# A change to a kernel

A Trainium2 kernel in raw Bass. Each change is traced through the code before it is run; then its result is given, and at the end why.

## The inputs

From the reference program:

~~~python
D_MODEL = 2048
BATCH = 1
SEQ = 256
DEPTH = 1
DEC_BATCH = 8
DEC_SEQ = 8
PAST_LEN = 256
PAGE_SIZE = 128
HEAD_DIM = 128
NSA_HEADS = 8
NSA_KV_HEADS = 2
NSA_GROUP = NSA_HEADS // NSA_KV_HEADS
CMP_LEN = 32
CMP_STRIDE = 16
SEL_BLOCK = 64
SEL_TOP_N = 16
WINDOW = 512
FORCE_BONUS = 1.0e4
MOBA_HEADS = 4
MOBA_BLOCK = 256
MOBA_TOP_K = 3
MEM_HEADS = 4
N_MEM = 256
NSA_Q_BLOCK = 64
MOBA_Q_BLOCK = 32
NSA_WIDTH = NSA_HEADS * HEAD_DIM
NSA_KV_WIDTH = NSA_KV_HEADS * HEAD_DIM
MOBA_WIDTH = MOBA_HEADS * HEAD_DIM
MEM_WIDTH = MEM_HEADS * HEAD_DIM
N_BRANCH = 3
IN_SPLITS = (NSA_WIDTH, 2 * NSA_KV_WIDTH, 2 * NSA_KV_WIDTH, 2 * NSA_KV_WIDTH, 3 * NSA_HEADS, NSA_WIDTH,
             MOBA_WIDTH, 2 * MOBA_WIDTH, MOBA_WIDTH, MEM_WIDTH, MEM_WIDTH, N_BRANCH * D_MODEL)
IN_WIDTH = sum(IN_SPLITS)
RMS_EPS = 1e-6
NEG_INF = -1e30
kernel_name = 'hybrid_nsa_moba_memory_step'
_drawn_inputs = setup_inputs
def setup_inputs(seed: int = 0) -> dict:
    key = jax.random.key(seed)
    ks = jax.random.split(key, 24)
    f32 = jnp.float32
    n_pages = PAST_LEN // PAGE_SIZE
    n_pool = (5 * DEC_BATCH * n_pages + 3) // 4
    win_rows = min(WINDOW, PAST_LEN)
    def nrm(k, shape, scale):
        return jax.random.normal(k, shape, f32) * scale
    page_table = jax.random.permutation(ks[0], n_pool)[:DEC_BATCH * n_pages].reshape(DEC_BATCH, n_pages).astype(jnp.int32)
    return {
        'x_prompt': nrm(ks[1], (BATCH, SEQ, D_MODEL), 1.0),
        'x_sample': nrm(ks[2], (DEC_BATCH, DEC_SEQ, D_MODEL), 1.0),
        'cache_cmp_kv': nrm(ks[3], (DEPTH, n_pool, PAGE_SIZE, 2, NSA_KV_HEADS, HEAD_DIM), 1.0),
        'cache_sel_kv': nrm(ks[4], (DEPTH, n_pool, PAGE_SIZE, 2, NSA_KV_HEADS, HEAD_DIM), 1.0),
        'cache_moba_kv': nrm(ks[5], (DEPTH, n_pool, PAGE_SIZE, 2, MOBA_HEADS, HEAD_DIM), 1.0),
        'cache_win_kv': nrm(ks[6], (DEPTH, DEC_BATCH, win_rows, 2, NSA_KV_HEADS, HEAD_DIM), 1.0),
        'cache_mem_kv': nrm(ks[7], (DEPTH, DEC_BATCH, N_MEM, 2, MEM_HEADS, HEAD_DIM), 1.0),
        'page_table': page_table,
        'mem_prompt': nrm(ks[8], (BATCH, N_MEM, D_MODEL), 1.0),
        'norm_g': 1.0 + nrm(ks[9], (DEPTH, D_MODEL), 0.1),
        'w_in': nrm(ks[10], (DEPTH, D_MODEL, IN_WIDTH), D_MODEL ** -0.5),
        'phi_pos': nrm(ks[11], (DEPTH, 2, CMP_LEN, HEAD_DIM), 0.1),
        'phi_w1': nrm(ks[12], (DEPTH, 2, CMP_LEN, HEAD_DIM, HEAD_DIM), (CMP_LEN * HEAD_DIM) ** -0.5),
        'phi_w2': nrm(ks[13], (DEPTH, 2, HEAD_DIM, HEAD_DIM), HEAD_DIM ** -0.5),
        'mem_norm_g': 1.0 + nrm(ks[14], (DEPTH, D_MODEL), 0.1),
        'w_mem_kv': nrm(ks[15], (DEPTH, D_MODEL, 2 * MEM_WIDTH), D_MODEL ** -0.5),
        'w_br_nsa': nrm(ks[16], (DEPTH, NSA_WIDTH, D_MODEL), NSA_WIDTH ** -0.5),
        'w_br_moba': nrm(ks[17], (DEPTH, MOBA_WIDTH, D_MODEL), MOBA_WIDTH ** -0.5),
        'w_br_mem': nrm(ks[18], (DEPTH, MEM_WIDTH, D_MODEL), MEM_WIDTH ** -0.5),
        'w_out': nrm(ks[19], (DEPTH, D_MODEL, D_MODEL), D_MODEL ** -0.5),
        'final_norm_g': 1.0 + nrm(ks[20], (D_MODEL,), 0.1),
    }
def setup_inputs(seed=0):
    import zlib
    import numpy as np
    out = dict(_drawn_inputs(seed))
    spreads = {}
    factors = {'phi_pos': 5.805}
    for name, (base, spread) in spreads.items():
        noise = np.random.default_rng([zlib.crc32(name.encode()), seed]).standard_normal(out[name].shape)
        drawn = base * np.exp(spread * noise) if base else spread * noise
        out[name] = jnp.asarray(drawn.astype(out[name].dtype))
    for name, factor in factors.items():
        out[name] = (out[name] * factor).astype(out[name].dtype)
    return out
~~~

## The kernel

This version passes the check below. Parts that the changes do not touch are left out, as marked.

~~~python
import numpy as np
import concourse.bass as bass
from concourse import mybir
from contextlib import ExitStack
P = 128
D_MODEL, SEQ, DEC_BATCH, DEC_SEQ, PAST, PAGE = 2048, 256, 8, 8, 256, 128
HD, NSA_H, GROUPS, MOBA_H, MEM_H, N_MEM = 128, 8, 2, 4, 4, 256
REP = NSA_H // GROUPS
CMP_LEN, CMP_STRIDE = 32, 16
N_CMP = SEQ // CMP_STRIDE - 1
EPS = 1e-6
NEG = -1e30
KB = D_MODEL // P
N_SMP = DEC_BATCH * DEC_SEQ
TOK = SEQ + N_SMP
HEADS = NSA_H + MOBA_H + MEM_H
PAGES = PAST // PAGE
KEYS_S = PAST + DEC_SEQ
SEQS = DEC_BATCH + 1
# ... lines 20 to 26 left out
HALF = TOK // 2
# ... lines 28 to 34 left out
AX = mybir.AxisListType.X
class Chain:
    def __init__(self, eng, sem):
        self.eng, self.sem, self.n, self.reg, self.per, self.at = eng, sem, 0, None, 0, 0
    def loop(self, reg, per):
        self.reg, self.per, self.at = reg, per, 0
# ... lines 41 to 43 left out
        self.reg, self.at = None, 0
    def add(self, ins):
        self.at += 1
        ins.then_inc(self.sem, 1)
        return self.n + self.at if self.reg is None else self.reg * self.per + (self.n + self.at)
    def wait(self, mark):
        self.eng.wait_ge(self.sem, mark)
    def link(self, ins):
        self.wait(self.add(ins))
    def settle(self):
        self.n, self.at = self.n + self.at, 0
def build(nc, A):
    ctx = ExitStack()
    with ctx:
        def sem(name):
            return ctx.enter_context(nc.semaphore(name))
# ... lines 60 to 63 left out
        def at(name, shape, dt, offset):
            size = 4 * int(np.prod(shape[1:]))
            assert offset % 32 == 0 and offset + size <= LIMIT - 64, (name, offset, size)
            return nc.alloc_sbuf_tensor_at(name, shape, dt, offset=offset)
# ... lines 68 to 76 left out
        ident = fixed("ident", [P, P])
        ones = fixed("ones", [P, P])
        gains = fixed("gains", [P, 3, KB])
        w_phi2 = fixed("w_phi2", [P, 2, P])
        dist = fixed("dist", [P, 2 * SEQ])
        mask_cmp = fixed("mask_cmp", [P, 2, CMP_STRIDE])
# ... lines 83 to 90 left out
        nmx = fixed("nmx", [P, 8])
# ... lines 92 to 94 left out
        hid = fixed("hid", [P, 2, SEQS * GROUPS * N_CMP])
# ... lines 96 to 99 left out
        F = top[0]
        Z_, O_, Q_, K_, V_, G_ = F, F + 20480, F + 40960, F + 61440, F + 81920, F + 94208
# ... lines 102 to 106 left out
        m_sq = at("m_sq", [P, KB, N_MEM], f32, Z_)
        x_ss = at("x_ss", [P, TOK], f32, V_ + 2560)
        m_ss = at("m_ss", [P, N_MEM], f32, V_ + 3840)
        cmp_t = at("cmp_t", [P, 2, 2 * SEQS + 1, SEQ], f32, Z_)
# ... lines 111 to 114 left out
        c_lo = at("c_lo", [P, 2 * SEQS + 1, SEQ], f32r, Z_)
        c_lo_pos = at("c_lo_pos", [P, CMP_STRIDE, (2 * SEQS + 1) * CMP_STRIDE], f32r, Z_)
# ... lines 117 to 126 left out
        z_t = at("z_t", [P, HEADS, TOK], f32, Z_)
        o_t = at("o_t", [P, HEADS, TOK], f32, O_)
        g0_t = at("g0_t", [P, KB, TOK], f32, Q_)
        oz_hi = at("oz_hi", [P, HEADS, TOK], f32r, Z_)
# ... lines 131 to 135 left out
        p_win = fixed("p_win", [P, 384])
        p_x = fixed("p_x", [P, 2, SEQ])
        assert top[0] <= K_ + 4 * 4 * TOK
        top[0] = G_ + 4608
        pt_ab = fixed("pt_ab", [P, 2, 512])
# ... lines 141 to 147 stand in the diff
        top[0] = K_ + 5632
        kt_nsa = fixed("kt_nsa", [P, 4, KEYS_S])
        kt_moba = fixed("kt_moba", [P, 4, KEYS_S])
        kt_mem = fixed("kt_mem", [P, 4, N_MEM])
        assert top[0] <= V_
# ... lines 153 to 155 left out
        vs_moba = fixed("vs_moba", [P, 2, 4 * P])
        vs_mem = fixed("vs_mem", [P, 2, 4 * P])
# ... lines 158 to 163 left out
        ptb_mem = fixed("ptb_mem", [P, 2, P])
        assert top[0] <= G_ + 4608
        top[0] = G_ + 4608
        vs_new = fixed("vs_new", [P, 8 * P])
        ptb_nsa = fixed("ptb_nsa", [P, 3, P])
        ptb_moba = fixed("ptb_moba", [P, 2, P])
# ... lines 170 to 176 left out
        top[0] = Z_
# ... lines 178 to 184 left out
        bank = [ctx.enter_context(nc.psum_tensor(f"bank{n}", [P, 512], f32)) for n in range(8)]
        W, (S0, S1, S2, P0, P1, OB) = bank[:2], bank[2:]
        gate_dram = nc.dram_tensor("gate_scratch", [N_SMP, NG], f32, kind="Internal").ap()
        vc_dram = nc.dram_tensor("vc_scratch", [2 * DEC_BATCH * N_CMP, P], f32, kind="Internal").ap()
        vnew_dram = nc.dram_tensor("vnew_scratch", [N_SMP, 8 * P], f32, kind="Internal").ap()
        def two(name):
            return [sem(f"{name}{u}") for u in range(2)]
        raw_ready, hi_ready, lo_ready, mm_done, w_free = [two(n) for n in ("raw_ready", "hi_ready", "lo_ready", "mm_done", "w_free")]
        v_out, g12_rdy = two("v_out"), two("g12_rdy")
        m_in, next_in = [[sem(f"{name}{n}") for n in range(4)] for name in ("m_in", "next_in")]
        x_in, first_in, second_in = [[sem(f"{name}{n}") for n in range(len(HEAD))] for name in ("x_in", "first_in", "second_in")]
        first_gd = [sem(f"first_gd{n}") for n in range(len(HEAD))]
        v_raw_in = [sem(f"v_raw_in{n}") for n in range(4)]
        v_hi_rdy, v_lo_rdy = sem("v_hi_rdy"), sem("v_lo_rdy")
        (gains_in, ones_rdy, second_hi, second_lo, next_hi, next_lo, x_squared, m_squared, x_summed, m_summed, ss_done, rms_v, rms_r, hi_x, lo_x, hi_m, lo_m, gn_in, gn_rdy, gn_done, gn_copied,
         consts_in, g_turned, g_tanh, g_rows, pages_in, cmp_in, cmp_in2, c_hi_rdy, c_lo_rdy, c_half, mem_back, pos_in, own_cmp, hid_x, hid_e, hid_rdy, kc_done,
         kc_rdy, im_v, im_r, im_rdy, v_turned, v_rows_rdy, kv_out, gate_wr, gate_rd, vnew_wr, win_wr) = [sem(n) for n in (
             "gains_in ones_rdy second_hi second_lo next_hi next_lo x_squared m_squared x_summed m_summed ss_done rms_v rms_r hi_x lo_x hi_m lo_m gn_in gn_rdy gn_done gn_copied "
# ... lines 203 to 210 stand in the diff
                             "brow_ready brow_copied bo_ready bo_copied pad_zero new_zero pc_zero pb_zero bias_in").split()]
        (oz_rdy, oz_hi_rdy, oz_lo_rdy, mrg_rdy, mrg_hi_rdy, mrg_lo_rdy, y_in, y_sums, y_half, y_put, y_pres, y_squared, y_ssd, y_v, y_r, y_turned, y_inv, y_gained, y_rdy, y_wr) = [
            sem(n) for n in ("oz_rdy oz_hi_rdy oz_lo_rdy mrg_rdy mrg_hi_rdy mrg_lo_rdy y_in y_sums y_half y_put y_pres y_squared y_ssd y_v y_r "
                             "y_turned y_inv y_gained y_rdy y_wr").split()]
        dve_chain = sem("dve_chain")
        carrier = sem("carrier")
# ... lines 217 to 219 left out
        def positions(half):
            return slice(0, CMP_STRIDE) if half is None else slice(half * CMP_STRIDE // 2, (half + 1) * CMP_STRIDE // 2)
# ... lines 222 to 237 left out
        pb_cmp = pb[0:64, 288:288 + N_CMP]
# ... lines 239 to 249 left out
        def _(sp):
# ... lines 251 to 321 left out
            def load_values(b):
                for n in range(PAGES):
                    page = page_regs.pop((b, n))
                    sp.dma_start(vs_sel[:, n, :], A["sel_v"][bass.ds(page, 1)].rearrange("a p c -> p (a c)")).then_inc(vs_in, 16)
                    sp.dma_start(vs_moba[:, n, :], A["moba_v"][bass.ds(page, 1)].rearrange("a p c -> p (a c)")).then_inc(vs_in, 16)
                sp.dma_start(vs_win[:], A["win_v"][b].rearrange("n p c -> p n c")).then_inc(vs_in, 16)
                sp.dma_start(vs_mem[:], A["mem_v"][b].rearrange("n p c -> p n c")).then_inc(vs_in, 16)
                if b == 0:
                    sp.wait_ge(new_zero, 3)
                for rows, cols in ((slice(0, DEC_SEQ), slice(0, 4 * P)), (slice(P - DEC_SEQ, P), slice(4 * P, 8 * P))):
                    sp.dma_start(vs_new[rows, cols], vnew_dram[b * DEC_SEQ:(b + 1) * DEC_SEQ, cols]).then_inc(vs_in, 16)
                sp.dma_start(vs_new[32:32 + N_CMP, 0:2 * P].rearrange("n (g e) -> n g e", g=GROUPS),
                             vc_dram[2 * b * N_CMP:2 * (b + 1) * N_CMP, :].rearrange("(g n) e -> n g e", g=GROUPS)).then_inc(vs_in, 16)
            for i in range(NSA_H):
                weight_tile(1, J_Z + i + 1)
                if i == NSA_H - 1:
                    sp.wait_ge(o_ready, NSA_H)
# ... lines 339 to 345 left out
                if i == NSA_H - 2:
                    sp.wait_ge(s_ready, 3 * NSA_H)
                    sp.wait_ge(kv_out, 32)
                    sp.wait_ge(smp_saved, 2)
# ... lines 350 to 366 left out
        def _(pool):
# ... lines 368 to 404 left out
            nc.gpsimd.tensor_copy(q_smp[:].rearrange("p b h t -> p h b t"), q_t[:, :, SEQ:TOK].rearrange("p h (b t) -> p h b t", t=DEC_SEQ)).then_inc(smp_saved, 1)
            nc.gpsimd.tensor_copy(k_smp[:], kv_t[:, 4:12, SEQ:TOK]).then_inc(smp_saved, 1)
# ... lines 407 to 413 left out
            pool.wait_ge(s_ready, 3 * NSA_H)
            for b in range(DEC_BATCH):
# ... lines 416 to 420 left out
                nc.gpsimd.tensor_copy(qb_pad[:, 0:MOBA_H, 0:DEC_SEQ], q_smp[:, b, NSA_H:NSA_H + MOBA_H, :]).then_inc(b_staged, 1)
                nc.gpsimd.tensor_copy(qb_pad[:, MOBA_H:, DEC_SEQ:2 * DEC_SEQ], q_smp[:, b, NSA_H + MOBA_H:HEADS, :]).then_inc(b_staged, 1)
                if b == 0:
                    pool.wait_ge(o_ready, NSA_H)
                    nc.gpsimd.memset(vs_new[:], 0.0).then_inc(new_zero, 1)
                    nc.gpsimd.memset(ptb_moba[:], 0.0).then_inc(new_zero, 1)
                    nc.gpsimd.memset(ptb_mem[:], 0.0).then_inc(new_zero, 1)
# ... lines 428 to 435 left out
            with pool.Fori(0, KB // 2 - 1) as k:
                for u in range(2):
# ... lines 438 to 440 left out
                    nc.gpsimd.tensor_tensor(y_ss[:], y_ss[:], y_sq[:, u, :], ALU.add).then_inc(y_sums, 1)
            pool.wait_ge(win_wr, 16 * DEC_BATCH)
# ... lines 443 to 446 left out
        def _(act):
            def split_hi(u, j):
                act.wait_ge(raw_ready[u], j * 16 + 16)
                act.wait_ge(mm_done[u], j + 1)
                nc.scalar.activation(w_hi[:, u], raw[:, u], ACT.Copy).then_inc(hi_ready[u], 1)
# ... lines 452 to 467 left out
            def second_high(n):
                k0, k1 = HEAD[n]
                act.wait_ge(second_in[max(n, 1)], 16)
                nc.scalar.activation(w_hi[:, 1, k0:k1], raw[:, 1, k0:k1], ACT.Copy).then_inc(second_hi, 1)
            def next_high(n):
                act.wait_ge(next_in[n], 16)
                nc.scalar.activation(w_hi[:, 0, 4 * n:4 * n + 4], raw[:, 0, 4 * n:4 * n + 4], ACT.Copy).then_inc(next_hi, 1)
# ... lines 475 to 519 left out
            def turned_v(u, n, idx, m, new):
# ... lines 521 to 524 left out
                nc.scalar.activation(v_rows[:, :, bass.ds(idx * P, P)],
                                     tb[:, 0:256].rearrange("p (n d) -> p n d", n=2), ACT.Copy).then_inc(v_rows_rdy, 1)
# ... lines 527 to 536 left out
            for n in range(2):
                nc.scalar.activation(mem_rows[:, n, :], (S2, OB)[n][:], ACT.Copy, scale=st[:, 10 + n:11 + n]).then_inc(v_rows_rdy, 2)
# ... lines 539 to 545 left out
            def cmp_high(c, q0, q1, half=None):
                src, dst = raw_blocks(c, q0, q1, half), high_blocks(q0, q1, half)
                nc.scalar.activation(dst, src, ACT.Copy).then_inc(c_hi_rdy, 1)
# ... lines 549 to 552 left out
            act.wait_ge(cmp_in2, 16 * PAGES * 2 * (DEC_BATCH - FIRST_SEQS))
# ... lines 554 to 574 left out
            for n in range(4):
                act.wait_ge(v_raw_in[n], 16)
                nc.scalar.activation(w_hi[:, 1, 4 * n:4 * n + 4], raw[:, 1, 4 * n:4 * n + 4], ACT.Copy).then_inc(v_hi_rdy, 1)
            act.sem_inc(hi_ready[1], 1)
            act.wait_ge(vcs_ready, 1)
            nc.scalar.activation(vc_rows[0:DEC_BATCH * N_CMP].rearrange("p n e -> p (n e)"), S0[0:DEC_BATCH * N_CMP, 0:2 * P], ACT.Copy).then_inc(vcs_copied, 1)
            act.wait_ge(vcs_copied, 1)
            for n in range(2):
                act.dma_start(vc_dram[n * DEC_BATCH * N_CMP:(n + 1) * DEC_BATCH * N_CMP, :], vc_rows[0:DEC_BATCH * N_CMP, n, :]).then_inc(vcs_wr, 16)
# ... lines 584 to 586 left out
                for u in range(2):
                    turned_v(u, k * 2 + (4 + u), k * 2 + u, k * 2 + u, k * 2 + u)
            def softmax_rows(p, n, bias):
                nc.scalar.activation(p, p, ACT.Exp, bias=bias, accum_out=sums[:, n:n + 1]).then_inc(exp_done, 1)
            with act.Fori(0, 3) as k:
                value_pair(k)
# ... lines 593 to 599 stand in the diff
                act.wait_ge(max_rdy, i * 4 + 3)
                softmax_rows(p_win[:, 0:128], 4, nmx[:, 4:5])
                softmax_rows(p_win[:, 128:384], 5, nmx[:, 5:6])
                act.wait_ge(max_rdy, i * 4 + 4)
                for q in range(2):
                    softmax_rows(cross_rows(i, q), 6 + q, nmx[:, 6 + q:7 + q])
            def sample_exps(b):
                act.wait_ge(bmax_rdy, b * 2 + 1)
                nc.scalar.activation(pb_past, pb_past, ACT.Exp, bias=nmx[:, 0:1], accum_out=sums[:, 0:1]).then_inc(bexp_done, 1)
                nc.scalar.activation(pb_cmp, S0[0:64, 272:272 + N_CMP], ACT.Exp, bias=nmx[0:64, 1:2],
                                     accum_out=sums[0:64, 1:2]).then_inc(bexp_done, 1)
                act.wait_ge(bmax_rdy, b * 2 + 2)
                nc.scalar.activation(pb_x, pb_x, ACT.Exp, bias=nmx[:, 2:3], accum_out=sums[:, 2:3]).then_inc(bexp_done, 1)
            def z_tanh_tile(u, i):
                split_hi(u, i + (J_Z + 1))
                act.wait_ge(z_rdy, i * 2 + u + 1)
                if i + u:
                    act.wait_ge(z_done, i * 2 + u)
                nc.scalar.activation(z_tmp[:], z_t[:, i * 2 + u, :], ACT.Tanh, scale=0.5).then_inc(z_tanh, 1)
            prompt_exps(0)
            value_pair(3)
            for u in range(2):
# ... lines 622 to 628 stand in the diff
                nc.scalar.activation(o_t[:, i + NSA_H, 0:SEQ], OB[:, SEQ:2 * SEQ], ACT.Copy).then_inc(o_copied, 1)
                if i + 1 < NSA_H:
                    prompt_exps(i + 1)
                else:
                    sample_exps(0)
                z_tanh_tile(1, i)
            def gate0_tile(u, b):
                split_hi(u, b + (J_G0 + 1))
                act.wait_ge(w_free[u], b + (J_G0 + 2))
                nc.scalar.activation(g0_t[:, b * 2 + u, :], g0_t[:, b * 2 + u, :], ACT.Tanh, scale=0.5).then_inc(g0_rdy, 1)
            for b in range(DEC_BATCH):
                gate0_tile(0, b)
                if b + 1 < DEC_BATCH:
                    sample_exps(b + 1)
                act.wait_ge(bo_ready, b + 1)
                nc.scalar.activation(o_win[:], OB[:, 64:P], ACT.Copy).then_inc(bo_copied, 1)
                nc.scalar.activation(o_t[:, NSA_H:HEADS, SEQ + b * DEC_SEQ:SEQ + (b + 1) * DEC_SEQ].rearrange("p (q h) t -> p q h t", q=2),
                                     OB[:, P:2 * P].rearrange("p (h q t) -> p q h t", q=4, t=DEC_SEQ)[:, 0:2], ACT.Copy).then_inc(bo_copied, 1)
                gate0_tile(1, b)
            def oz_high(h0, h1):
                for h in range(h0, h1):
                    act.wait_ge(oz_rdy, h + 1)
                    nc.scalar.activation(oz_hi[:, h, :], oz[:, h % 2, :], ACT.Copy).then_inc(oz_hi_rdy, 1)
            oz_high(0, 4)
            for k in range(KB // 2):
# ... lines 654 to 660 left out
                for u in range(2):
                    split_hi(u, k * 3 + (J_MRG + 3))
                    act.wait_ge(mrg_rdy, k * 2 + u + 1)
                    nc.scalar.activation(mrg_hi[:, k * 2 + u, :], bt[:, 0, :], ACT.Copy).then_inc(mrg_hi_rdy, 1)
# ... lines 665 to 668 left out
            def gained_half(u, h):
                kb = KB - 2 + u
                act.wait_ge(y_put, 2 * h + u + 1)
                nc.scalar.activation(y_out[:, h, kb, :], y_t[:, kb, h * HALF:(h + 1) * HALF], ACT.Copy, scale=gains[:, 2, kb:kb + 1]).then_inc(y_gained, 1)
# ... lines 673 to 690 left out
        def _(dve):
            ch = Chain(dve, dve_chain)
# ... lines 693 to 702 left out
            def root_input(n, total, v_sem):
                nc.vector.tensor_scalar(rt[:, 0, 0:n], total, 1.0 / D_MODEL, EPS, ALU.mult, ALU.add).then_inc(v_sem, 1)
# ... lines 705 to 717 left out
            def key_tile(n, bk, j):
                dve.wait_ge(mm_done[n % 2], j + 2)
                nc.vector.tensor_tensor(kv_t[:, 4 + n, :], bk[:, 0:TOK], inv[:], ALU.mult).then_inc(w_free[n % 2], 1)
# ... lines 721 to 731 left out
            def add_quarter(sq, n, squared, summed):
                dve.wait_ge(squared, n + 1)
                nc.vector.tensor_tensor(sq[:, 0:4], sq[:, 0:4], sq[:, 4 * n:4 * n + 4], ALU.add).then_inc(summed, 1)
                dve.wait_ge(summed, n)
            def add_last(sq, total, summed):
                nc.vector.tensor_tensor(sq[:, 0:2], sq[:, 0:2], sq[:, 2:4], ALU.add).then_inc(summed, 1)
                dve.wait_ge(summed, 4)
                nc.vector.tensor_tensor(total, sq[:, 0, :], sq[:, 1, :], ALU.add).then_inc(summed, 1)
# ... lines 740 to 757 left out
            gained(w_gn[:], slice(0, KB), NGP).then_inc(gn_rdy, 1)
# ... lines 759 to 795 left out
            nc.vector.tensor_scalar(st[:, 8:10], P1[:, N_MEM:N_MEM + 2], 1.0 / D_MODEL, EPS, ALU.mult, ALU.add).then_inc(im_v, 1)
# ... lines 797 to 804 left out
            nc.vector.scalar_tensor_tensor(y, t, 1.5, y, ALU.add, ALU.mult).then_inc(im_rdy, 1)
            ch.settle()
            dve.wait_ge(g_tanh, 1)
            nc.vector.tensor_scalar(gate_rows[:], gate_rows[:], 0.5, 0.5, ALU.mult, ALU.add).then_inc(g_rows, 1)
# ... lines 809 to 812 left out
            for k in range(2):
                for u in range(2):
                    dve.wait_ge(mm_done[u], J_MEM + 2 + k)
                    nc.vector.tensor_tensor(kv_t[:, 12 + 2 * k + u, 0:N_MEM], ((S0, S1), W)[k][u][:, 0:N_MEM], inv_m[:], ALU.mult).then_inc(w_free[u], 1)
# ... lines 817 to 827 left out
            for k in range(2):
                for u in range(2):
# ... lines 830 to 832 left out
                    rows = kv_t[:, 2 * k + u, 0:SEQ].rearrange("p (g n s) -> p g s n", g=PAGES, s=CMP_STRIDE)
                    nc.vector.tensor_copy(cmp_t[:, k, 2 * DEC_BATCH + u, :].rearrange("p (g s n) -> p g s n", g=PAGES, s=CMP_STRIDE),
                                          rows).then_inc(own_cmp, 1)
                    split_lo(u, J_CMP + k + 1)
            ch.settle()
            def query_tile(u, j, slot):
                dve.wait_ge(mm_done[u], j + 2)
                nc.vector.scalar_tensor_tensor(slot, W[u][:, 0:TOK], SCALE, inv[:], ALU.mult, ALU.mult).then_inc(w_free[u], 1)
# ... lines 841 to 854 left out
            def hidden_in(c):
                first, second = ((S0, P0), (S1, P1))[c]
                rows = hx[:, c, 0:270].rearrange("p (q n) -> p q n", n=N_CMP)
# ... lines 858 to 860 left out
                nc.vector.scalar_tensor_tensor(rows, second[:, 0:288].rearrange("p (q n) -> p q n", n=CMP_STRIDE)[:, :, 1:CMP_STRIDE],
                                               st[:, c:c + 1], rows, ALU.add, ALU.add).then_inc(hid_x, 1)
            def hidden_out(c):
                dve.wait_ge(hid_e, c + 1)
                ch.link(nc.vector.tensor_scalar(he[:, c, 0:270], he[:, c, 0:270], 0.5, 0.5, ALU.mult, ALU.add))
                nc.vector.tensor_tensor(hid[:, c, :], hx[:, c, 0:270], he[:, c, 0:270], ALU.mult).then_inc(hid_rdy, 1)
# ... lines 867 to 889 left out
            nc.vector.tensor_copy(kc[:].rearrange("p s n -> p (s n)"), S2[:, 0:270]).then_inc(kc_rdy, 1)
            dve.wait_ge(kv_out, 32)
            dve.wait_ge(smp_saved, 2)
            for g in range(GROUPS):
                own = S2[:, (2 * DEC_BATCH + g) * N_CMP:(2 * DEC_BATCH + g + 1) * N_CMP]
                nc.vector.tensor_copy(kv_t[:, 3 + g, TOK - N_CMP:TOK], own)
                nc.vector.tensor_copy(kv_t[:, 4 + g, SEQ:SEQ + N_CMP], own).then_inc(kc_rdy, 1)
            def prompt_softmax(i):
# ... lines 898 to 906 stand in the diff
                dve.wait_ge(s_ready, i * 3 + 2)
                ch.link(nc.vector.scalar_tensor_tensor(p_win[:], dist[:, 128:512], slope, S1[:, 0:384], ALU.mult, ALU.add))
# ... lines 909 to 915 stand in the diff
                                                           dist[:, 128:512], slope_x, S2[:, 0:384], ALU.mult, ALU.add))
                    nc.vector.reduce_max(nmx[:, 6:7], cross_rows(i, 0), AX, negate=True)
                    nc.vector.reduce_max(nmx[:, 7:8], cross_rows(i, 1), AX, negate=True).then_inc(max_rdy, 1)
                else:
                    ch.link(nc.vector.scalar_tensor_tensor(p_x[:].rearrange("p q n -> p (q n)"),
                                                           dist[:], slope_x, S2[:],
                                                           ALU.mult, ALU.add))
                    nc.vector.reduce_max(nmx[:, 6:8], p_x[:], AX, negate=True).then_inc(max_rdy, 1)
                dve.wait_ge(exp_done, i * 8 + 6)
                ch.link(nc.vector.reciprocal(rsc[:, 0:6], sums[:, 0:6]))
# ... lines 926 to 933 stand in the diff
                scale_p(p_win[:, 128:384], 5, 1, 2).then_inc(p_ready, 1)
                dve.wait_ge(exp_done, i * 8 + 8)
                ch.link(nc.vector.reciprocal(rsc[:, 6:8], sums[:, 6:8]))
                nc.vector.tensor_scalar_mul(cross_rows(i, 0), cross_rows(i, 0), rsc[:, 6:7])
                nc.vector.tensor_scalar_mul(cross_rows(i, 1), cross_rows(i, 1), rsc[:, 7:8]).then_inc(p_ready, 1)
            def sample_softmax(b):
                dve.wait_ge(bs_ready, b * 2 + 1)
                nc.vector.reduce_max(nmx[0:64, 1:2], S0[0:64, 272:272 + N_CMP], AX, negate=True)
                ch.link(nc.vector.tensor_tensor_reduce(out=pb_past, in0=S0[:, 0:KEYS_S], in1=bias_nsa[:], scale=1.0,
                                                       scalar=NEG, op0=ALU.add, op1=ALU.max, accum_out=st[:, 2:3]))
                nc.vector.tensor_scalar_mul(nmx[:, 0:1], st[:, 2:3], -1.0).then_inc(bmax_rdy, 1)
                dve.wait_ge(bs_ready, b * 2 + 2)
                ch.link(nc.vector.tensor_tensor_reduce(out=pb_x, in0=S1[:, 0:KEYS_S], in1=bias_x[:], scale=1.0,
                                                       scalar=NEG, op0=ALU.add, op1=ALU.max, accum_out=st[:, 3:4]))
                nc.vector.tensor_scalar_mul(nmx[:, 2:3], st[:, 3:4], -1.0).then_inc(bmax_rdy, 1)
                dve.wait_ge(bexp_done, b * 3 + 2)
                nc.vector.reciprocal(rsc[:, 0:1], sums[:, 0:1])
                ch.link(nc.vector.reciprocal(rsc[0:64, 1:2], sums[0:64, 1:2]))
# ... lines 952 to 954 left out
                ch.link(nc.vector.reciprocal(rsc[:, 2:3], sums[:, 2:3]))
# ... lines 956 to 961 left out
            nc.vector.memset(vc_g[:], 0.0).then_inc(pc_zero, 1)
            nc.vector.memset(p_c[:], 0.0).then_inc(pc_zero, 1)
# ... lines 964 to 969 left out
            def z_scaled(u, i):
                dve.wait_ge(mm_done[u], i + (J_Z + 2))
                ch.link(nc.vector.tensor_tensor(z_t[:, i * 2 + u, :], W[u][:, 0:TOK], inv[:], ALU.mult))
                dve.sem_inc(w_free[u], 1)
                dve.sem_inc(z_rdy, 1)
                split_lo(u, i + (J_Z + 1))
            def z_gated(u, i):
# ... lines 977 to 982 stand in the diff
                nc.vector.tensor_copy(pt_ab[:, 0, :], P0[:]).then_inc(pt_copied, 1)
                dve.wait_ge(pt_ready, i * 3 + 3)
                cols = 384 if i < MOBA_H else 512
                nc.vector.tensor_copy(pt_x[:].rearrange("p n q -> p (n q)")[:, 0:cols], S2[:, 0:cols]).then_inc(pt_copied, 1)
                z_scaled(0, i)
                if i + 1 < NSA_H:
                    prompt_softmax(i + 1)
                else:
                    dve.wait_ge(bias_in, 32)
                    dve.wait_ge(gate_rd, 24 * 16)
                    nc.vector.memset(pb[:, KEYS_S:3 * P - DEC_SEQ], 0.0).then_inc(pb_zero, 1)
# ... lines 994 to 999 stand in the diff
                dve.wait_ge(mm_done[u], b + (J_G0 + 2))
                nc.vector.tensor_tensor(g0_t[:, b * 2 + u, :], W[u][:, 0:TOK], inv[:], ALU.mult).then_inc(w_free[u], 1)
            dve.wait_ge(z_done, HEADS)
            for b in range(DEC_BATCH):
                dve.wait_ge(bpt_ready, b * 2 + 1)
                if b == 0:
                    dve.wait_ge(new_zero, 3)
                for t, c in ((ptb_moba, 0), (ptb_mem, DEC_SEQ)):
                    nc.vector.tensor_copy(t[:].rearrange("p m (h t) -> p (m h) t", t=32)[:, :, c:c + DEC_SEQ],
                                          P1[:, 0:2 * P].rearrange("p (m t) -> p m t", t=32)[:, :, c:c + DEC_SEQ]).then_inc(bpt_copied, 1)
                dve.wait_ge(bpt_ready, b * 2 + 2)
# ... lines 1011 to 1017 stand in the diff
                dve.wait_ge(bo_ready, b + 1)
                dve.wait_ge(bo_copied, 3 * b + 2)
                nc.vector.tensor_tensor(o_t[:, 0:NSA_H, SEQ + b * DEC_SEQ:SEQ + (b + 1) * DEC_SEQ],
                                        OB[:, 0:64].rearrange("p (h t) -> p h t", t=DEC_SEQ),
                                        o_win[:].rearrange("p (h t) -> p h t", t=DEC_SEQ), ALU.add).then_inc(bo_copied, 1)
                gate0_scaled(1, b)
                split_lo(1, b + (J_G0 + 1))
            def oz_split(h0, h1):
                for h in range(h0, h1, 2):
                    for u in range(2):
                        if h:
                            dve.wait_ge(oz_lo_rdy, h + u - 1)
                        nc.vector.scalar_tensor_tensor(oz[:, u, :], o_t[:, h + u, :], 0.5, z_t[:, h + u, :], ALU.mult,
                                                       ALU.mult).then_inc(oz_rdy, 1)
                    for u in range(2):
# ... lines 1033 to 1039 stand in the diff
                for br in range(2):
                    for u in range(2):
                        dve.wait_ge(mm_done[u], k * 3 + (J_MRG + br + 2))
                        nc.vector.tensor_tensor(g12[:, u, br, :], W[u][:, 0:TOK], inv[:], ALU.mult).then_inc(w_free[u], 1)
                        split_lo(u, k * 3 + (J_MRG + br + 1))
                        if k == 0 and br * 2 + u < 3:
                            oz_split(4 + 4 * (br * 2 + u), 8 + 4 * (br * 2 + u))
                for u in range(2):
                    banks = ((S0, S1, S2), (P0, P1, OB))[u]
                    dve.wait_ge(mm_done[u], k * 3 + (J_MRG + 4))
                    dve.wait_ge(g0_rdy, KB)
                    dve.wait_ge(g12_rdy[u], k * 2 + 2)
                    dve.wait_ge(mrg_lo_rdy, k * 2 + (u + 1))
                    nc.vector.scalar_tensor_tensor(bt[:, 0, :], g0_t[:, k * 2 + u, :], 1.0, banks[0][:, 0:TOK], ALU.add, ALU.mult)
                    ch.link(nc.vector.scalar_tensor_tensor(bt[:, 1, :], g12[:, u, 0, :], 1.0, banks[1][:, 0:TOK], ALU.add, ALU.mult))
                    nc.vector.scalar_tensor_tensor(bt[:, 2, :], g12[:, u, 1, :], 1.0, banks[2][:, 0:TOK], ALU.add,
                                                   ALU.mult).then_inc(w_free[u], 1)
                    ch.link(nc.vector.tensor_tensor(bt[:, 0, :], bt[:, 0, :], bt[:, 1, :], ALU.add))
                    dve.wait_ge(w_free[u], k * 3 + (J_MRG + 4))
                    nc.vector.tensor_tensor(bt[:, 0, :], bt[:, 0, :], bt[:, 2, :], ALU.add).then_inc(mrg_rdy, 1)
# ... lines 1060 to 1063 left out
            def out_block(u, k):
                dve.wait_ge(mm_done[u], k + (J_OUT + 2))
                nc.vector.scalar_tensor_tensor(one(y_t, k * 2 + u), W[u][:, 0:TOK], 0.5, one(y_t, k * 2 + u), ALU.mult,
                                               ALU.add).then_inc(w_free[u], 1)
# ... lines 1068 to 1076 left out
            def half_added(u, h):
                slot = y_t[:, KB - 2 + u, h * HALF:(h + 1) * HALF]
                bk = ((P0, P1), (S2, OB))[h][u]
                ch.link(nc.vector.scalar_tensor_tensor(slot, bk[:, 0:HALF], 0.5, slot, ALU.mult, ALU.add))
                return nc.vector.scalar_tensor_tensor(slot, bk[:, HALF:TOK], 0.5, slot, ALU.mult, ALU.add)
            def low_added(u):
                slot = y_t[:, KB - 2 + u, :]
# ... lines 1084 to 1088 left out
            def last_square(h):
                slot = y_t[:, KB - 1, h * HALF:(h + 1) * HALF]
# ... lines 1091 to 1093 left out
            def mean(h):
                dve.wait_ge(y_ssd, h + 1)
                nc.vector.tensor_scalar(v, S0[:, 256 * h:256 * h + 2], 1.0 / D_MODEL, EPS, ALU.mult, ALU.add).then_inc(y_v, 1)
            def newton(h):
# ... lines 1098 to 1104 left out
                for n in range(2):
                    nc.vector.tensor_scalar_mul(y_diag[:, n, :], ident[:], st[:, 3 + n:4 + n]).then_inc(y_turned, 1)
# ... lines 1107 to 1123 left out
            nc.vector.tensor_tensor(y_sum[:, 0, :], y_sum[:, 0, :], y_last[:, 1, :], ALU.add).then_inc(y_pres, 1)
# ... lines 1125 to 1142 left out
        def _(pe):
# ... lines 1144 to 1205 left out
            nc.tensor.matmul(P1[:, 0:TOK], ones[:], x_ss[:], start=True, stop=True).then_inc(ss_done, 1)
# ... lines 1207 to 1216 left out
            nc.tensor.matmul(P1[:, 0:N_MEM], ones[:], m_ss[:], start=True, stop=True).then_inc(ss_done, 1)
# ... lines 1218 to 1235 left out
            for t in range(4):
                u, j = t % 2, J_MEM + 2 + t // 2
                pe.wait_ge(lo_ready[u], j + 2)
                for i in range(4):
                    kb = 4 * t + i
                    high, low = (w[:, u, 4 * i:4 * i + 4, :].rearrange("p k c -> p (k c)") for w in (w_hi, w_lo))
                    for n in range(2):
                        out, rows = (S2, OB)[n], slice(n * P, (n + 1) * P)
# ... lines 1244 to 1275 left out
            nc.tensor.matmul(S2[:, 0:270], w_phi2[:, 0, :], hid[:, 0, :], start=True, stop=True).then_inc(kc_done, 1)
# ... lines 1277 to 1280 left out
            def first_value_pair():
                part(0, J_V, h_hi, h_lo, TOK, ALL)
                pe.wait_ge(hid_rdy, 2)
                for n in range(2):
                    rows = hid[:, 1, n * DEC_BATCH * N_CMP:(n + 1) * DEC_BATCH * N_CMP]
                    mm = nc.tensor.matmul(S0[0:DEC_BATCH * N_CMP, n * P:(n + 1) * P], rows, w_phi2[:, 1, :], start=True, stop=True)
# ... lines 1287 to 1300 left out
            def prompt_scores(i):
                g = i // REP
                flat = kv_t[:].rearrange("p a c -> p (a c)")
                k0 = (g + 4) * TOK
                c0 = N_CMP + P
                nc.tensor.matmul(S0[:, 0:c0], q_t[:, i, 0:P], flat[:, k0 - N_CMP:k0 + P], start=True, stop=True)
                nc.tensor.matmul(S0[:, c0:c0 + SEQ + N_CMP], q_t[:, i, P:SEQ], flat[:, k0:k0 + SEQ + N_CMP],
                                 start=True, stop=True).then_inc(s_ready, 1)
# ... lines 1309 to 1316 stand in the diff
                    nc.tensor.matmul(S2[:, 0:P], q_t[:, i + NSA_H, 0:P], kv_t[:, i + 8, P:SEQ], start=True, stop=True)
                nc.tensor.matmul(S2[:, c1 - P:c1], q_t[:, i + NSA_H, 0:P], kv_t[:, i + 8, 0:P], start=True, stop=True)
                nc.tensor.matmul(S2[:, c1:c1 + SEQ], q_t[:, i + NSA_H, P:SEQ], kv_t[:, i + 8, 0:SEQ],
                                 start=True, stop=True).then_inc(s_ready, 1)
            def prompt_turn(i):
                if i == 0:
# ... lines 1323 to 1329 stand in the diff
                pe.wait_ge(p_ready, i * 3 + 3)
                if i < MOBA_H:
                    flat = p_x[:].rearrange("p q n -> p (q n)")
                    for m in range(3):
                        mm = nc.tensor.transpose(S2[:, m * P:(m + 1) * P], flat[:, m * P:(m + 1) * P], ident[:])
                else:
                    for kb in range(2):
                        for q in range(2):
                            c0 = P * (kb ^ (1 - q))
                            mm = nc.tensor.transpose(S2[:, kb * SEQ + q * P:kb * SEQ + (q + 1) * P], p_x[:, q, c0:c0 + P], ident[:])
                mm.then_inc(pt_ready, 1)
            def prompt_values(i):
# ... lines 1342 to 1355 stand in the diff
                    flat = pt_x[:].rearrange("p n q -> p (n q)")
                    nc.tensor.matmul(OB[:, SEQ:2 * SEQ], v_rows[:, 0, (i + 4) * P:(i + 5) * P], flat[:, 0:SEQ], start=True, stop=False)
                    mm = nc.tensor.matmul(OB[:, SEQ + P:2 * SEQ], v_rows[:, 1, (i + 4) * P:(i + 5) * P], flat[:, SEQ:384],
                                          start=False, stop=True)
                else:
                    for kb in range(2):
                        mm = nc.tensor.matmul(OB[:, SEQ:2 * SEQ], v_rows[:, kb, (i + 4) * P:(i + 5) * P], pt_x[:, kb, :],
                                              start=(kb == 0), stop=(kb == 1))
                mm.then_inc(o_ready, 1)
            def sample_scores(b):
                pe.wait_ge(b_staged, b * 4 + 4)
                pe.wait_ge(kt_in, b * 96 + 96)
                for g in range(GROUPS):
                    nc.tensor.matmul(S0[32 * g:32 * g + 32, 272:272 + N_CMP], q_smp[:, b, REP * g:REP * g + REP, :].rearrange("p h t -> p (h t)"),
                                     kc[:, b * 2 + g, :], start=True, stop=True)
                for n in range(4):
                    g = n % 2
                    mm = nc.tensor.matmul(S0[32 * n:32 * n + 32, 0:KEYS_S], q_smp[:, b, REP * g:REP * g + REP, :].rearrange("p h t -> p (h t)"), kt_nsa[:, n, :],
                                          start=True, stop=True)
                mm.then_inc(bs_ready, 1)
                for h in range(MOBA_H):
                    nc.tensor.matmul(S1[32 * h:32 * h + 32, 0:KEYS_S], qb_pad[:, h, :], kt_moba[:, h, :], start=True, stop=False)
                for h in range(MEM_H):
                    mm = nc.tensor.matmul(S1[32 * h:32 * h + 32, DEC_SEQ:KEYS_S], qb_pad[:, MOBA_H + h, :], kt_mem[:, h, :], start=False, stop=True)
                mm.then_inc(bs_ready, 1)
            def sample_turn(b):
# ... lines 1382 to 1387 stand in the diff
                mm.then_inc(bpt_ready, 1)
                nc.tensor.transpose(P0[:, 2 * P:3 * P], pb[:, 2 * P:3 * P], ident[:]).then_inc(bpt_ready, 1)
            def sample_values(b):
                pe.wait_ge(bpt_copied, b * 3 + 3)
                pe.wait_ge(vs_in, b * 144 + 144)
                if b == 0:
# ... lines 1394 to 1413 stand in the diff
                for m in range(2):
                    mm = nc.tensor.transpose(OB[:, m * P:(m + 1) * P], o_rows[:, m, :], ident[:])
                mm.then_inc(bo_ready, 1)
            first_value_pair()
            with pe.Fori(1, 3) as k:
# ... lines 1419 to 1423 left out
            for i in range(NSA_H):
# ... lines 1425 to 1436 left out
                if i + 1 < NSA_H:
# ... lines 1438 to 1442 left out
            for b in range(DEC_BATCH):
# ... lines 1444 to 1516 left out
def kernel(**inputs):
# ... lines 1518 to 1546 left out
    mask_cmp = np.zeros((P, 2, CMP_STRIDE), np.float32)
# ... lines 1548 to 1598 left out
        both = np.stack([kv[:, ks], kv[:, vs]], 1)
# ... lines 1600 to 1609 left out
~~~

## The check

Each version is built for the chip and then run in the instruction-level simulator with its race detector on. The run must end, and the outputs must be finite and agree with the reference within bounds. A version can fail by a data race, a semaphore race, a deadlock, NaN or inf, wrong values, a read of memory that it has not written, or a refusal by the build. The simulator fills memory that was never written with NaN and refuses most reads of bytes that still belong to an earlier tile. The race detector takes semaphore waits and drains, with what follows from them, as order. Queue order serves between TensorE's matmuls and transposes, except in the row-tile case below; on another engine it does not order a compute instruction's write after an earlier compute instruction's read, whatever the distance. It also counts as data races, when nothing orders them, two engines on one PSUM bank and 32-partition quadrant, reads included; two matmuls from different row tiles of one tiling mode into one bank and quadrant; and two Pool instructions in which different Q7 cores both read or both write the same 16 partitions, the cores being counted from each operand's start partition. A wait on an engine's compute instruction covers its earlier compute instructions. Most reads of SBUF or PSUM bytes last written under another tensor's name are refused, padding included.

## Change 1, to the kernel above

~~~diff
--- before.py
+++ after.py
@@ -141,7 +141,8 @@
         pt_x = fixed("pt_x", [P, 2, SEQ])
         vc_g = fixed("vc_g", [P, P])
         z_tmp = fixed("z_tmp", [P, TOK])
-        p_c = at("p_c", [P, 2, P], f32, Z_ + 15 * 4 * TOK)
+        p_c = at("p_c", [P, P], f32, Z_ + 15 * 4 * TOK)
+        p_cq = p_c[:, 0:64].rearrange("p (q n) -> p q n", q=2)
         top[0] = K_
         pb = fixed("pb", [P, 5 * P])
         o_rows = fixed("o_rows", [P, 2, P])
@@ -203,8 +204,8 @@
              "consts_in g_turned g_tanh g_rows pages_in cmp_in cmp_in2 c_hi_rdy c_lo_rdy c_half mem_back pos_in own_cmp hid_x hid_e hid_rdy kc_done "
              "kc_rdy im_v im_r im_rdy v_turned v_rows_rdy kv_out gate_wr gate_rd vnew_wr win_wr").split()]
         (s_ready, vc_rdy, max_rdy, exp_done, p_ready, pt_ready, pt_copied, o_ready, o_copied, z_rdy, z_tanh, z_done, g0_rdy,
-         smp_saved, pt_win_copied) = [sem(n) for n in ("s_ready vc_rdy max_rdy exp_done p_ready pt_ready pt_copied o_ready "
-                                        "o_copied z_rdy z_tanh z_done g0_rdy smp_saved pt_win_copied").split()]
+         smp_saved, pt_win_copied, c_added) = [sem(n) for n in ("s_ready vc_rdy max_rdy exp_done p_ready pt_ready pt_copied o_ready "
+                                        "o_copied z_rdy z_tanh z_done g0_rdy smp_saved pt_win_copied c_added").split()]
         (b_staged, kt_in, vs_in, bs_ready, vcs_ready, vcs_copied, vcs_wr, bmax_rdy, bexp_done, bp_ready, bpt_ready, bpt_copied, brow_ready,
          brow_copied, bo_ready, bo_copied, pad_zero, new_zero, pc_zero, pb_zero, bias_in) = [
             sem(n) for n in ("b_staged kt_in vs_in bs_ready vcs_ready vcs_copied vcs_wr bmax_rdy bexp_done bp_ready bpt_ready bpt_copied "
@@ -593,7 +594,7 @@
             def prompt_exps(i):
                 act.wait_ge(max_rdy, i * 4 + 1)
                 for q in range(2):
-                    softmax_rows(p_c[:, q, 0:N_CMP], q, nmx[:, q:q + 1])
+                    softmax_rows(p_cq[:, q, 0:N_CMP], q, nmx[:, q:q + 1])
                 act.wait_ge(max_rdy, i * 4 + 2)
                 softmax_rows(p_sel[:, 0:128], 2, nmx[:, 2:3])
                 softmax_rows(p_sel[:, 128:384], 3, nmx[:, 3:4])
@@ -622,7 +623,7 @@
                 act.wait_ge(v_out[u], 16 * 7)
             for i in range(NSA_H):
                 act.wait_ge(pt_ready, i * 3 + 2)
-                nc.scalar.activation(pt_ab[:, 1, :], P1[:], ACT.Copy).then_inc(pt_win_copied, 1)
+                nc.scalar.activation(pt_ab[:, 1, 0:384], P1[:, 0:384], ACT.Copy).then_inc(pt_win_copied, 1)
                 z_tanh_tile(0, i)
                 act.wait_ge(o_ready, i + 1)
                 nc.scalar.activation(o_t[:, i, 0:SEQ], OB[:, 0:SEQ], ACT.Copy)
@@ -898,9 +899,9 @@
                 slope = slopes[:, i:i + 1]
                 slope_x = slopes[:, i + NSA_H:i + NSA_H + 1]
                 dve.wait_ge(s_ready, i * 3 + 1)
-                nc.vector.tensor_tensor(p_c[:, 0, 0:N_CMP], S0[:, 0:N_CMP], mask_cmp[:, 0, 0:N_CMP], ALU.add)
-                ch.link(nc.vector.tensor_tensor(p_c[:, 1, 0:N_CMP], S0[:, 384 + N_CMP:384 + 2 * N_CMP], mask_cmp[:, 1, 0:N_CMP], ALU.add))
-                nc.vector.reduce_max(nmx[:, 0:2], p_c[:, :, 0:N_CMP], AX, negate=True).then_inc(max_rdy, 1)
+                nc.vector.tensor_tensor(p_cq[:, 0, 0:N_CMP], S0[:, 0:N_CMP], mask_cmp[:, 0, 0:N_CMP], ALU.add)
+                ch.link(nc.vector.tensor_tensor(p_cq[:, 1, 0:N_CMP], S0[:, 384 + N_CMP:384 + 2 * N_CMP], mask_cmp[:, 1, 0:N_CMP], ALU.add))
+                nc.vector.reduce_max(nmx[:, 0:2], p_cq[:, :, 0:N_CMP], AX, negate=True).then_inc(max_rdy, 1)
                 ch.link(nc.vector.scalar_tensor_tensor(p_sel[:], dist[:, 128:512], slope, S0[:, N_CMP:384 + N_CMP], ALU.mult, ALU.add))
                 nc.vector.reduce_max(nmx[:, 2:3], p_sel[:, 0:128], AX, negate=True)
                 nc.vector.reduce_max(nmx[:, 3:4], p_sel[:, 128:384], AX, negate=True).then_inc(max_rdy, 1)
@@ -909,7 +910,8 @@
                 nc.vector.reduce_max(nmx[:, 4:5], p_win[:, 0:128], AX, negate=True)
                 nc.vector.reduce_max(nmx[:, 5:6], p_win[:, 128:384], AX, negate=True).then_inc(max_rdy, 1)
                 if i % REP == 0:
-                    nc.vector.tensor_copy(vc_g[0:N_CMP, :], S1[0:N_CMP, 384:512]).then_inc(vc_rdy, 1)
+                    for r in range(0, 64, 32):
+                        nc.vector.tensor_copy(vc_g[r:r + N_CMP, :], S1[r:r + N_CMP, 384:512]).then_inc(vc_rdy, 1)
                 dve.wait_ge(s_ready, i * 3 + 3)
                 if i < MOBA_H:
                     ch.link(nc.vector.scalar_tensor_tensor(p_x[:].rearrange("p q n -> p (q n)")[:, 0:384],
@@ -926,8 +928,8 @@
                 def scale_p(p, n, q, br):
                     return nc.vector.tensor_scalar(p, p, rsc[:, n:n + 1], gate_rows[:, q, i * 3 + br:i * 3 + br + 1],
                                                    ALU.mult, ALU.mult)
-                scale_p(p_c[:, 0, 0:N_CMP], 0, 0, 0)
-                scale_p(p_c[:, 1, 0:N_CMP], 1, 1, 0)
+                scale_p(p_cq[:, 0, 0:N_CMP], 0, 0, 0)
+                scale_p(p_cq[:, 1, 0:N_CMP], 1, 1, 0)
                 scale_p(p_sel[:, 0:128], 2, 0, 1)
                 scale_p(p_sel[:, 128:384], 3, 1, 1).then_inc(p_ready, 1)
                 scale_p(p_win[:, 0:128], 4, 0, 2)
@@ -977,6 +979,10 @@
                 slot = z_t[:, i * 2 + u, :]
                 dve.wait_ge(z_tanh, i * 2 + (u + 1))
                 nc.vector.scalar_tensor_tensor(slot, z_tmp[:], 1.0, slot, ALU.add, ALU.mult).then_inc(z_done, 1)
+            def compressed_added(i):
+                dve.wait_ge(o_copied, i + 1)
+                slot = o_t[:, i, P:SEQ]
+                nc.vector.tensor_tensor(slot, slot, P1[:, 0:P], ALU.add).then_inc(c_added, 1)
             dve.wait_ge(vcs_wr, 32)
             for i in range(NSA_H):
                 dve.wait_ge(pt_ready, i * 3 + 1)
@@ -994,6 +1000,7 @@
                     dve.wait_ge(pb_zero, 1)
                     sample_softmax(0)
                 z_gated(0, i)
+                compressed_added(i)
                 z_scaled(1, i)
                 z_gated(1, i)
             def gate0_scaled(u, b):
@@ -1011,7 +1018,8 @@
                 nc.vector.tensor_copy(ptb_nsa[:].rearrange("p n c -> p (n c)"), P0[:, 0:3 * P]).then_inc(bpt_copied, 1)
                 gate0_scaled(0, b)
                 dve.wait_ge(brow_ready, b + 1)
-                nc.vector.tensor_copy(o_rows[:].rearrange("p n c -> p (n c)"), OB[:, 0:2 * P]).then_inc(brow_copied, 1)
+                nc.vector.tensor_copy(o_rows[:, 0, :], OB[:, 0:P])
+                nc.vector.tensor_copy(o_rows[:, 1, :], S2[:, 0:P]).then_inc(brow_copied, 1)
                 split_lo(0, b + (J_G0 + 1))
                 if b + 1 < DEC_BATCH:
                     sample_softmax(b + 1)
@@ -1033,7 +1041,7 @@
                         dve.wait_ge(oz_hi_rdy, h + u + 1)
                         nc.vector.tensor_tensor(oz_lo[:, h + u, :], oz[:, u, :], oz_hi[:, h + u, :].bitcast(f32),
                                                 ALU.subtract).then_inc(oz_lo_rdy, 1)
-            dve.wait_ge(o_copied, NSA_H)
+            dve.wait_ge(c_added, NSA_H)
             dve.wait_ge(bo_copied, 3 * DEC_BATCH)
             oz_split(0, 4)
             for k in range(KB // 2):
@@ -1309,8 +1317,9 @@
                 nc.tensor.matmul(S1[:, 0:128], q_t[:, i, 0:P], kv_t[:, g + 6, 0:P], start=True, stop=True)
                 mm = nc.tensor.matmul(S1[:, 128:384], q_t[:, i, P:SEQ], kv_t[:, g + 6, 0:SEQ], start=True, stop=True)
                 if i % REP == 0:
-                    mm = nc.tensor.matmul(S1[0:N_CMP, 384:512], hid[:, 1, (2 * DEC_BATCH + g) * N_CMP:(2 * DEC_BATCH + g + 1) * N_CMP],
-                                          w_phi2[:, 1, :], start=True, stop=True)
+                    for r in range(0, 64, 32):
+                        mm = nc.tensor.matmul(S1[r:r + N_CMP, 384:512], hid[:, 1, (2 * DEC_BATCH + g) * N_CMP:(2 * DEC_BATCH + g + 1) * N_CMP],
+                                              w_phi2[:, 1, :], start=True, stop=True)
                 mm.then_inc(s_ready, 1)
                 c1 = P if i < MOBA_H else SEQ
                 if i >= MOBA_H:
@@ -1323,7 +1332,10 @@
                     pe.wait_ge(v_rows_rdy, 12 + 2)
                 for n, (bk, p) in enumerate(((P0, p_sel), (P1, p_win))):
                     pe.wait_ge(p_ready, i * 3 + (n + 1))
-                    nc.tensor.transpose(bk[:, 384:512], p_c[:, n, :], ident[:])
+                    if n:
+                        pe.wait_ge(c_added, i)
+                    if n == 0:
+                        nc.tensor.transpose(bk[:, 384:512], p_c[:], ident[:])
                     for m in range(3):
                         mm = nc.tensor.transpose(bk[:, m * P:(m + 1) * P], p[:, m * P:(m + 1) * P], ident[:])
                     mm.then_inc(pt_ready, 1)
@@ -1342,14 +1354,16 @@
                 g = i // REP
                 pe.wait_ge(pt_copied, i * 2 + 2)
                 pe.wait_ge(pt_win_copied, i + 1)
-                pe.wait_ge(vc_rdy, g + 1)
+                pe.wait_ge(vc_rdy, 2 * g + 2)
                 pe.wait_ge(o_copied, i)
-                pt_sel, pt_win, pt_c = pt_ab[:, 0, :], pt_ab[:, 1, :], pt_ab[:, :, 384:512]
+                pt_sel, pt_win, pt_c = pt_ab[:, 0, :], pt_ab[:, 1, :], pt_ab[:, 0, 384:512]
                 nc.tensor.matmul(OB[:, 0:SEQ], v_rows[:, 0, g * P:(g + 1) * P], pt_sel[:, 0:SEQ], start=True, stop=False)
                 nc.tensor.matmul(OB[:, P:SEQ], v_rows[:, 1, g * P:(g + 1) * P], pt_sel[:, SEQ:384], start=False, stop=False)
                 nc.tensor.matmul(OB[:, 0:SEQ], v_rows[:, 0, (g + 2) * P:(g + 3) * P], pt_win[:, 0:SEQ], start=False, stop=False)
                 nc.tensor.matmul(OB[:, P:SEQ], v_rows[:, 1, (g + 2) * P:(g + 3) * P], pt_win[:, SEQ:384], start=False, stop=False)
-                nc.tensor.matmul(OB[:, 0:SEQ].rearrange("p (q c) -> p q c", q=2), vc_g[:], pt_c, start=False, stop=True)
+                for q in range(2):
+                    rows = slice(32 * q, 32 * q + 32)
+                    nc.tensor.matmul((OB[:, 0:P], P1[:, 0:P])[q], vc_g[rows, :], pt_c[rows, :], start=(q == 1), stop=True)
                 if i == MOBA_H:
                     pe.wait_ge(mem_back, 1)
                 if i < MOBA_H:
@@ -1382,6 +1396,8 @@
                 pe.wait_ge(bp_ready, b * 2 + 1)
                 for m in range(2):
                     nc.tensor.transpose(P0[:, m * P:(m + 1) * P], pb[:, m * P:(m + 1) * P], ident[:])
+                if b == 0:
+                    pe.wait_ge(c_added, NSA_H)
                 pe.wait_ge(bp_ready, b * 2 + 2)
                 for m in range(2):
                     mm = nc.tensor.transpose(P1[:, m * P:(m + 1) * P], pb[:, (3 + m) * P:(4 + m) * P], ident[:])
@@ -1394,20 +1410,20 @@
                     pe.wait_ge(o_copied, NSA_H)
                 pe.wait_ge(bo_copied, 3 * b)
                 quarter = [slice(32 * n, 32 * n + 32) for n in range(4)]
-                for m in range(3):
+                for m in range(2):
                     for n, r in enumerate(quarter):
                         vs = (vs_sel, vs_win)[n // 2]
-                        values = vs[:, m, n % 2 * P:n % 2 * P + P] if m < 2 else vs_new[:, n * P:(n + 1) * P]
-                        nc.tensor.matmul(OB[r, 0:P], ptb_nsa[:, m, r], values, start=(m == 0), stop=(m == 2))
-                for m in range(3):
-                    for n, r in enumerate(quarter):
-                        if m < 2:
-                            nc.tensor.matmul(OB[r, P:2 * P], ptb_moba[:, m, r], vs_moba[:, m, n * P:(n + 1) * P], start=(m == 0), stop=False)
-                        else:
-                            nc.tensor.matmul(OB[r, P:2 * P], ptb_nsa[:, 2, r], vs_new[:, (4 + n) * P:(5 + n) * P], start=False, stop=False)
+                        nc.tensor.matmul(OB[r, 0:P], ptb_nsa[:, m, r], vs[:, m, n % 2 * P:n % 2 * P + P], start=(m == 0), stop=False)
+                for n, r in enumerate(quarter):
+                    nc.tensor.matmul(OB[r, 0:P], ptb_nsa[0:64, 2, r], vs_new[0:64, n * P:(n + 1) * P], start=False, stop=True)
+                for n, r in enumerate(quarter):
+                    nc.tensor.matmul(S2[r, 0:P], ptb_nsa[96:P, 2, r], vs_new[96:P, (4 + n) * P:(5 + n) * P], start=True, stop=False)
                 for m in range(2):
                     for n, r in enumerate(quarter):
-                        mm = nc.tensor.matmul(OB[r, P:2 * P], ptb_mem[:, m, r], vs_mem[:, m, n * P:(n + 1) * P], start=False, stop=(m == 1))
+                        nc.tensor.matmul(S2[r, 0:P], ptb_moba[:, m, r], vs_moba[:, m, n * P:(n + 1) * P], start=False, stop=False)
+                for m in range(2):
+                    for n, r in enumerate(quarter):
+                        mm = nc.tensor.matmul(S2[r, 0:P], ptb_mem[:, m, r], vs_mem[:, m, n * P:(n + 1) * P], start=False, stop=(m == 1))
                 mm.then_inc(brow_ready, 1)
             def sample_columns(b):
                 pe.wait_ge(brow_copied, b + 1)
~~~

### Trace

1. Hunks in order.
 - `p_c` becomes [P,P] at the same offset, with a view `p_cq` over columns 0:64 as (q, 32).
 - `c_added` is a new semaphore.
 - The ACT exps use `p_cq`. The ACT window copy shrinks to `P1[:, 0:384]`.
 - DVE softmax and scaling use `p_cq`. `vc_g` gets two copies, at rows 0 and 32, so `vc_rdy` rises by 2 per group.
 - New `compressed_added(i)`: o_t columns P:SEQ += P1.
 - `o_rows` comes from OB and S2. The wait before `oz_split` is now on `c_added`.
 - PE: S1 vc matmul at r=0 and 32; one p_c transpose, into P0; wait `c_added` i before P1; K=32 compressed matmuls into OB and P1; `c_added` 8 before sample P1; sample values use K=64, K=32 and bank S2.

2. Layout of p_c. Each q takes 32 columns: q=0 fills 0..14 and q=1 fills 32..46. `memset(p_c[:], 0.0)` covers all 128 columns under the name p_c, so the transpose reads only written bytes. The tensor is 512 bytes where it was 1024, inside z slot 15 (1280 bytes), so no space is gained. Transposed, rows 0:32 of `P0[:,384:512]` hold q=0 weights and rows 32:64 hold q=1. `pt_copied` moves all of P0 into `pt_ab[:,0,:]`. `pt_ab[:,1,384:512]` is no longer written; its only reader, the old `pt_c`, is gone.

3. vc_g. S1 gets M=15 outputs at partitions 0 and 32, both legal column tiles, columns 384:512 within the bank. Each has `start=True` in its own quadrant, and the data of earlier groups stays. `mm` is the second one, so `s_ready` still rises once. The copies write rows 0..14 and 32..46; rows 15..31 and 47..63 stay zero from the memset. Counts: i=0 gives 2, and values(0..3) wait 2*0+2=2; i=4 gives 4, and values(4..7) wait 4. Can the second copy at i=4 overtake values(3)? PE's loop order is left out; both copies stand behind the same `s_ready` 14 and the same DVE position as the old single copy, so whatever orders the first orders the second.

4. Compressed product. q=0: vc_g rows 0:32 by pt_c rows 0:32, accumulated in `OB[:,0:P]` with start False, where earlier matmuls set the bits. q=1: rows 32:64 into `P1[:,0:P]` with start True. DVE adds that to o_t columns 128:256, the q=1 queries. The arithmetic matches the old sum, gates included. Columns OB[P:SEQ] end without a stop; the Trainium skill (PSUM page) says last_mm has no observable effect, and the MOBA columns SEQ:SEQ+P already end the same way.

5. Do row tiles collide in one bank? Row tile 0 goes to OB and row tile 32 to P1. The other writers of these banks use K=128, another tiling mode. The two K=32 matmuls land in different banks, so no pair of row tiles from one mode meets.

6. P1 for writes by values(i). The preceding reader is ACT's copy, closed by `pe.wait_ge(pt_win_copied, i + 1)`. The new reader is compressed_added(i): it waits `o_copied` i+1, which ACT increments on its second copy after `o_ready` i+1. `o_ready` is on the last PE matmul and so covers the P1 write; `o_copied` covers the ACT write of `o_t[:, i, 0:SEQ]` just before it. The in-place add has one PSUM input and one SBUF input, which is legal.

7. P1 overwritten next. prompt_turn(i) waits `c_added` i before its P1 transposes: i=0 waits 0, i=1 waits 1, i=7 waits 7. The P0 transposes come before the wait and do not touch P1. sample_turn(0) waits `c_added` 8 before P1. ACT's next P1 read follows `pt_ready`, behind the same wait. Bank ownership is ordered throughout.

8. Can these waits form a cycle? Before compressed_added(i), DVE ran prompt_softmax(i+1), which needs exps(i+1); ACT runs those after incrementing `o_copied` to i+1. So `o_copied` i+1 is already met. For i=7 sample_softmax(0) needs sample_exps(0), again after `o_copied` 8. The z_gated(0,i) in front needs `z_tanh` 2i+1, which ACT gave before waiting on `o_ready`. PE's `c_added` i therefore needs nothing from PE beyond what `p_ready` for turn i already required. sample_turn(0) has the same shape. No cycle appears.

9. Sample values, OB. ptb_nsa block 2 is pb columns 256:384: new keys in rows 0..7, compressed in rows 32..46 (pb 288), pb_x starting at row 120. vs_new columns 0:4P hold data in rows 0:8 and 32:47 only, so rows 0:64 are enough. K=64 from partition 0 is legal, with outputs at quadrant starts.

10. Sample values, S2. vs_new columns 4P:8P hold data only in rows 120:128, so rows 96:128 are enough. Rows 96..119 of the transposed block are zero through `memset(pb[:, KEYS_S:3 * P - DEC_SEQ]`. This matmul has start True in each quadrant; the moba and mem matmuls accumulate with start False. The only K=32 row tile into S2 is 96, and K=64 writes only OB. TensorE MATMULs complete in program order by the Trainium skill (TensorE page), so the K=128 adds come after the start.

11. S2 ownership. Its last prompt reader is the DVE copy to pt_x, covered by `pt_copied` 16, which PE waited for in values(7). For b>=1 PE passes `brow_copied` in sample_columns and then `bo_copied` 3b. DVE's S2 copy carries `brow_copied` and covers the OB copy before it. Rewriting o_rows follows the `bo_ready` of the preceding sequence. Merge use of S2 comes after columns(7).

12. Reuse of pt_ab bytes by vs_new. The Pool memset waits `o_ready` 8, which covers the compressed matmuls' reads of pt_ab and vc_g. DVE adds no read of those bytes. z_t slot 15 is written after `pt_ready` of i=7 and its own exps, so p_c is finished with.

13. The final wait `c_added` 8 implies `o_copied` 8, so heads 8..15 from ACT are covered too. `c_added` is incremented only by compute instructions of one engine, DVE, so no semaphore race.

14. Weighing. No fault was found. The riskiest new access is DVE's read of P1 against the next window transposes, closed by `pe.wait_ge(c_added, i)` and, for samples, `pe.wait_ge(c_added, NSA_H)`. Remaining doubt lies in the unseen PE loop order and the mixed row tiles. The forecast is a pass.

Verdict before the run: it passes the check (chance of passing: 85 in 100).

### Result

The version passed the check. It also gave the right result on a Trainium2 chip.

## Why change 1 passed

A near version failed with a data race:

~~~text
PsumBankConflict: PSUM bank conflict (core 0): PE WRITE(bank6) and the earlier DVE READ(bank6) both use PSUM bank 6, partitions 0-31, and nothing orders them: the earlier instruction is DVE instruction #453 and engine PE is only synchronized with DVE instructions through #451.
Prior Instruction I-3272 : DVE TensorTensor wait:S[o_copied]>=8 out=[dt.float32@o_t_101_set+2368:[[5120, 128], [1, 128]]] in=[dt.float32@o_t_101_set+2368:[[5120, 128], [1, 128]], dt.float32@bank6_set:[[512, 128], [1, 128]]] op=AluOpType.add  update:S[c_added]++1
[cut]
~~~

From that version to this one:

~~~diff
--- before.py
+++ after.py
@@ -1397,4 +1397,6 @@
                 for m in range(2):
                     nc.tensor.transpose(P0[:, m * P:(m + 1) * P], pb[:, m * P:(m + 1) * P], ident[:])
+                if b == 0:
+                    pe.wait_ge(c_added, NSA_H)
                 pe.wait_ge(bp_ready, b * 2 + 2)
                 for m in range(2):
~~~

The easiest break is at the hand-over of `P1` to the sample phase. The new `compressed_added(7)` reads `P1[:, 0:P]` on DVE, and `sample_turn(0)` then transposes into `P1[:, m * P:(m + 1) * P]`.

`bp_ready` does not order the two. At i=7 DVE issues `sample_softmax(0)` first, then `z_gated(0, i)`, then `compressed_added(i)`, so the softmax can let PE go before the add. The line that closes it is `pe.wait_ge(c_added, NSA_H)`, since the eighth increment sits on the add itself.

The near version lacks exactly those two lines. Its message names the DVE add with `S[o_copied]>=8`, `S[c_added]++1` and `bank6`, which is `P1` counting from `W, (S0, S1, S2, P0, P1, OB)`. PE is synchronized only through #451, the add is #453. The PE write is not printed; it is likely the first `P1` transpose of `sample_turn(0)`, with #451 likely the end of `sample_softmax(0)`.

The rule is in the message and on the PSUM page of the Trainium skill: two engines on one bank and quadrant need an order. Between prompt heads, `pe.wait_ge(c_added, i)` does the same work.

The trace in hindsight. The forecast was right. Step 7 decided it: it lists waits 0, 1 and 7 for the turns and "sample_turn(0) waits `c_added` 8 before P1", and step 14 names that pair as the riskiest access. It did not show that `bp_ready` comes too early to help.

Step 5 is false: "The other writers of these banks use K=128". `OB[r, 0:P]` is also written with K=64, from `ptb_nsa[0:64, 2, r]`, as step 10 itself says. The K=32 matmuls still land apart, tile 0 in `OB` and tile 32 in `P1`.

Step 3 rested on the left-out PE loop order and on likeness to the old copy. The pass settles for this run the doubts about loop order and mixed row tiles; the chip gave the right result too.

To carry over. When a change adds a late PSUM read on one engine, find every later writer of that bank, in the next phase too, and check that it stands, directly or through another engine, behind a wait met by that read itself or by a later compute instruction or drain of the reading engine, and not only by an instruction the reading engine issued earlier.
